# A change to a kernel

A Trainium2 kernel in Tile. Each change is traced through the code before it is run; then its result is given, and at the end why.

## The inputs

From the reference program:

~~~python
D_MODEL = 1024
BATCH = 1
SEQ = 1024
DEPTH = 2
CHUNK = 64
LEFT_CHUNKS = 8
BAND = LEFT_CHUNKS + 1
ATTN_HEAD_DIM = 64
ATTN_HEADS = D_MODEL // ATTN_HEAD_DIM
MAX_REL = 256
DN_HEAD_DIM = 128
DN_HEADS = D_MODEL // DN_HEAD_DIM
DN_WIDTH = DN_HEADS * DN_HEAD_DIM
CONV_K = 4
D_FF = 4 * D_MODEL
EPS = 1e-6
N_MIXERS = 2
N_ATTN_LAYERS = (DEPTH + 1) // 2
N_DN_LAYERS = DEPTH // 2
kernel_name = "hybrid_chunk_attn_gated_deltanet_encoder"
_drawn_inputs = setup_inputs
def setup_inputs(seed: int = 0) -> dict:
    key = jax.random.key(seed)
    ks = jax.random.split(key, 18)
    f32 = jnp.float32
    def nrm(k, shape, fan_in, gain=1.0):
        return jax.random.normal(k, shape, f32) * (gain * fan_in ** -0.5)
    def gains(k, shape):
        return 1.0 + 0.02 * jax.random.normal(k, shape, f32)
    NA, NB = N_ATTN_LAYERS, N_DN_LAYERS
    x = jax.random.normal(ks[0], (BATCH, SEQ, D_MODEL), f32)
    attn_norm = gains(ks[1], (NA, D_MODEL))
    attn_w_qkv = nrm(ks[2], (NA, D_MODEL, 3 * D_MODEL), D_MODEL)
    attn_rel_bias = 0.1 * jax.random.normal(ks[3], (NA, ATTN_HEADS, 2 * MAX_REL + 1), f32)
    attn_w_o = nrm(ks[4], (NA, D_MODEL, D_MODEL), D_MODEL)
    dn_norm = gains(ks[5], (NB, D_MODEL))
    dn_w_in = nrm(ks[6], (NB, D_MODEL, 4 * DN_WIDTH + 2 * DN_HEADS), D_MODEL)
    dn_conv_w = nrm(ks[7], (NB, CONV_K, 3 * DN_WIDTH), CONV_K)
    dn_a_log = jnp.log(jax.random.uniform(ks[8], (NB, DN_HEADS), f32, 1.0, 16.0))
    dt = jnp.exp(jax.random.uniform(ks[9], (NB, DN_HEADS), f32,
                                    math.log(1e-3), math.log(1e-1)))
    dn_dt_bias = dt + jnp.log(-jnp.expm1(-dt))
    dn_head_norm = gains(ks[10], (NB, DN_HEAD_DIM))
    dn_w_o = nrm(ks[11], (NB, DN_WIDTH, D_MODEL), DN_WIDTH)
    mlp_norm = gains(ks[12], (DEPTH, D_MODEL))
    mlp_w_up = nrm(ks[13], (DEPTH, D_MODEL, D_FF), D_MODEL)
    mlp_w_down = nrm(ks[14], (DEPTH, D_FF, D_MODEL), D_FF, gain=0.5)
    final_norm = gains(ks[15], (D_MODEL,))
    return {"x": x, "attn_norm": attn_norm, "attn_w_qkv": attn_w_qkv,
            "attn_rel_bias": attn_rel_bias, "attn_w_o": attn_w_o,
            "dn_norm": dn_norm, "dn_w_in": dn_w_in, "dn_conv_w": dn_conv_w,
            "dn_a_log": dn_a_log, "dn_dt_bias": dn_dt_bias, "dn_head_norm": dn_head_norm,
            "dn_w_o": dn_w_o, "mlp_norm": mlp_norm, "mlp_w_up": mlp_w_up,
            "mlp_w_down": mlp_w_down, "final_norm": final_norm}
def setup_inputs(seed=0):
    import zlib
    import numpy as np
    out = dict(_drawn_inputs(seed))
    spreads = {}
    factors = {'attn_norm': 8.0,
     'attn_rel_bias': 5.131,
     'dn_norm': 3.475,
     'dn_head_norm': 16.223,
     'mlp_norm': 3.303,
     'final_norm': 8.173}
    for name, (base, spread) in spreads.items():
        noise = np.random.default_rng([zlib.crc32(name.encode()), seed]).standard_normal(out[name].shape)
        drawn = base * np.exp(spread * noise) if base else spread * noise
        out[name] = __import__('jax').numpy.asarray(drawn.astype(out[name].dtype))
    for name, factor in factors.items():
        out[name] = (out[name] * factor).astype(out[name].dtype)
    return out
~~~

## The kernel

This version passes the check below. Parts that the changes do not touch are left out, as marked.

~~~python
from contextlib import ExitStack
import concourse.bass as bass
import concourse.tile as tile
from concourse import mybir
from concourse.masks import make_identity
F32 = mybir.dt.float32
F32R = mybir.dt.float32r
I32 = mybir.dt.int32
AF = mybir.ActivationFunctionType
ALU = mybir.AluOpType
AX = mybir.AxisListType
PSUM = bass.MemoryType.PSUM
DRAM = bass.MemoryType.DRAM
P = 128
D = 1024
S = 1024
KT = D // P
HB = 512
BIG = 1.0e30
# ... lines 20 to 24 left out
SUMS = ("t1", "t2", "t3", "t4")
RAWS = ("11", "21", "22")
RAW = ((0, 0), (1, 0), (1, 1))
NAMES = ("11", "t2", "21", "t3", "t1", "t4", "22")
PRIORITY = {"dn_scans": 0, "dn_decays": 2, "dn_blocks": 3, "dn_solves": 0.5, "dn_inverses": 2,
            "dn_prep_values": 4, "dn_prep_queries": 5, "dn_loads": 2, "dn_outs": 7}
LATE = {5: 2, 6: 1, 7: 0}
ATT = (3, 2, 0.5, 1, 1, 0.7, 0.6)
RINGS = {"pt": 2, "po": 2, "sp": 1, "pr": 6, "bias": 3, "thi": 4, "tlo": 3, "oh": 1, "ot": 2}
ENGINES = {"dn_solves": ("vector",), "dn_decays": ("scalar",)}
POOLED = ()
def wide(col, p, n):
    return col.rearrange("p (q o) -> p q o", o=1).broadcast_to([p, col.shape[-1], n])
class Paced:
    def __init__(self, gens, slots):
        self.gens, self.slots = list(gens), slots
        self.total, self.done, self.at, self.n = sum(n for _, n in gens), 0, 0, len(gens)
    def step(self):
        while self.gens:
# ... lines 44 to 46 left out
            self.gens.pop(0)
# ... lines 48 to 56 left out
    def __init__(self, first, tags, second):
        self.first, self.tags, self.second = first, tags, second
    def tile(self, *args, tag, **more):
        return (self.first if tag in self.tags else self.second).tile(*args, tag=tag, **more)
ORD0 = (0, 1, 4, 6, 3, 5, 7, 2)
ORD1 = (1, 0, 3, 2, 5, 4, 7, 6)
# ... lines 63 to 69 stand in the diff
        self.end, self.by, self.table = 0.0, None, None
    @property
    def now(self):
        return self.at["tensor"]
    def load(self, engines):
        return max(self.at[e] for e in engines) - self.now
    def cost(self, engine, op, args, more):
# ... lines 77 to 94 left out
        t = 0.1 + n / 1220 + 0.09 * any(hasattr(more.get(x), "shape") for x in ("scale", "bias"))
        for f, table in ((AF.Exp, 0), (AF.Silu, 1)):
# ... lines 97 to 100 left out
    def spend(self, engine, op, args, more):
# ... lines 102 to 104 left out
        elif self.by == "vector" and (self.cost(engine, op, args, more) < 0.3 or op == "tensor_reduce"):
            start += G["c_small"]
        self.at[engine] = start + self.cost(engine, op, args, more)
        self.end, self.by = max(self.end, self.at[engine] + (G["c_pe"] if engine == "tensor" else G["c_other"])), engine
# ... lines 109 to 130 left out
class Task:
    def __init__(self, priority, steps):
        self.priority, self.steps, self.ready = priority, steps, 0.0
        self.engines = ENGINES.get(steps.__name__, ("vector", "scalar"))
class Ring:
# ... lines 136 to 140 left out
    def take(self):
        if len(self.held) == self.n:
            self.held.pop(0)
        self.held.append([self.new(), None])
# ... lines 145 to 149 left out
class Spare(Ring):
# ... lines 151 to 153 left out
    def take(self):
        spare = self.spare is not None and len(self.held) == self.n - 1
        if len(self.held) == self.n:
            spare = self.held.pop(0)[0] is self.spare
        self.held.append([self.spare if spare else self.new(), None])
# ... lines 159 to 165 left out
    def add(self, spare):
        self.n += 1
        self.spare = spare
class Trunk:
    def __init__(self, ctx, tc, a, phases=5):
# ... lines 171 to 176 left out
        self.dr = ctx.enter_context(tc.tile_pool(name="dr", bufs=1, space=DRAM))
# ... lines 178 to 220 left out
    def products(self, ps, hi, lo, rhs, h, k0=0, k1=KT):
# ... lines 222 to 231 left out
    def rsqrt_steps(self, v, n, who=""):
        nc = self.nc
        sm = self.d1 if who else self.sm
# ... lines 235 to 256 left out
        ps = aux()
# ... lines 258 to 269 left out
        ps = self.aux()
# ... lines 271 to 277 left out
    def row_bcast(self, col, dst, aux):
        nc = self.nc
        ps = aux()
        n = col.shape[-1]
        for t in range(n):
            c = col[:, t : t + 1].broadcast_to([P, P])
# ... lines 284 to 348 left out
    def final_norm(self, out):
# ... lines 350 to 357 left out
        def rest(xs, c, order, scaled, room=(), bank=None):
# ... lines 359 to 368 left out
            if not R:
                R.append(self.new_R())
# ... lines 371 to 390 left out
    def prep_up(self, xs, which, pool, xpool, spill):
# ... lines 392 to 399 left out
        def tile_done(k):
# ... lines 401 to 410 left out
            if k < 4:
# ... lines 412 to 415 left out
                t1.append(x0)
                yield
                return
            b12, d1 = xs[k - 4][:, HB:], t1[k - 4]
            nc.vector.scalar_tensor_tensor(b12, x1, w, b12, ALU.mult, ALU.subtract)
            t3.append(b12)
# ... lines 422 to 424 left out
            nc.vector.scalar_tensor_tensor(y1, x1, w, d1, ALU.mult, ALU.subtract)
            t2.append(y1)
            yield
            nc.vector.scalar_tensor_tensor(y0, x0, w, y1, ALU.mult, ALU.subtract)
            t4.append(y0)
# ... lines 430 to 470 left out
    def attention(self):
        nc, tc, a = self.nc, self.tc, self.a
        self.od = self.dr.tile([KT, P, S], F32, name="od")
        with ExitStack() as es:
# ... lines 475 to 482 left out
            for h in range(2):
# ... lines 484 to 486 left out
                if h == 0:
                    early.append(self.load_w(a["w_qkv"][0]))
# ... lines 489 to 492 left out
            self.begin({
                "acc": Ring(2, self.bank), "nt": Ring(3, self.nt), "pt": Ring(RINGS["pt"], ring("pt")),
                "po": Ring(RINGS["po"], ring("po")), "sp": Ring(RINGS["sp"], ring("sp", 2 * HB)),
                "pr": Ring(RINGS["pr"], ring("pr", 640, pb)), "bias": Ring(RINGS["bias"], ring("bias", 640, pb)),
# ... lines 497 to 514 left out
    def attn_jobs(self):
        jobs = []
        for p in range(KT):
            late = [(c, p, (1,)) for n, c in enumerate("kqv") if n >= LATE.get(p, 3)]
            soon = [(c, p + 1, (0,) if n >= LATE.get(p + 1, 3) else (0, 1)) for n, c in enumerate("kqv") if p + 1 < KT]
            jobs.append(late + soon)
        return jobs
    def attn_run(self, banks):
        nc = self.nc
        jobs = [j for l in [[("k", 0, (0, 1))]] + self.attn_jobs() for j in l]
        full = max(n for n, (c, p, halves) in enumerate(jobs) if 0 in halves)
# ... lines 526 to 533 left out
        def weights(n):
# ... lines 535 to 543 left out
            self.mark("panel", n)
# ... lines 545 to 549 left out
        self.add(G["abias"], self.attn_biases())
        self.add(G["att0"], self.attn_fronts())
        self.add(G["att1"], self.attn_backs())
        self.add(G["att2"], self.attn_values())
        self.queue = []
        for h in range(2):
            for c, r, ps in zip("vq", ("acc", "pt"), banks):
                self.add(G["att3"], self.attn_evac(c, 0, h, ps[h], r))
        for n, (c, p, halves) in enumerate(jobs):
            while n and ("panel", n) not in self.done:
                self.idle()
            hi, lo = panel.pop(n)
            if n + 1 < len(jobs):
                self.add(G["aw"], weights(n + 1))
            if c == "o":
                needs = [[("reload", 0, k)] for k in range(KT - 1)]
                needs.append([("out", KT - 1, hd, t) for hd in range(2) for t in (0, 2)])
                self.out_ahead(p, hi, lo, needs)
                continue
            for h in halves:
                ps = self.dense_bank()
                for k in range(KT):
                    xh, xl = self.arhs[k][h]
                    for m, (w, x) in enumerate(((hi, xh), (hi, xl), (lo, xh))):
                        nc.tensor.matmul(ps, w[:, k], x, start=(k == m == 0), stop=(k == KT - 1 and m == 2))
                        self.turn()
                self.add(G["att3"], self.attn_evac(c, p, h, ps, "acc"))
            if n == full:
                self.add(G["arl"], self.attn_reload())
            if n == len(jobs) - 3:
                self.mark("dense")
        self.finish_tasks()
        return self.orhs
    def out_ahead(self, m, hi, lo, needs):
        ps = self.dense_bank()
        for k in range(KT):
# ... lines 586 to 588 left out
            for n, (w, x) in enumerate(((hi, xh), (hi, xl), (lo, xh))):
# ... lines 590 to 592 left out
    def place(self, c, p, hd=0):
        key = c, p, hd
        if key not in self.heads:
            pool = self.pp[p % 2]
            if c == "V":
                self.heads[key] = pool.tile([P, S // P, 2, P], F32R, name=self.nm("V"), tag="V", bufs=1)
            else:
                self.heads[key] = pool.tile([P, S], F32R, name=self.nm(c), tag=c)
        return self.heads[key]
    def attn_evac(self, c, p, h, ps, ring):
# ... lines 603 to 620 left out
        elif c == "k":
# ... lines 622 to 631 left out
            yield from self.sleep(G["sl_kdup"])
        else:
            V = self.place("V", p)
# ... lines 635 to 646 left out
        self.mark(c, p, h)
# ... lines 648 to 653 left out
    def attn_biases(self):
        nc = self.nc
        for head in range(2 * KT):
            b = yield from self.take("bias")
            nc.sync.dma_start(b, self.a["rel"][head])
            yield from self.sleep(G["sl_bias"])
            nc.scalar.activation(b, b, AF.Copy, scale=-1.0)
            yield
            nc.vector.memset(b[0:64, 576:640], BIG)
            nc.vector.memset(b[64:128, 0:64], BIG)
            self.heads["bias", head] = b
            self.mark("bias", head)
            yield
    def attn_fronts(self):
        nc = self.nc
        tiles = [(n, *g, i) for n, g in enumerate(self.attn_groups()) for i in range(2)]
        last = {(p, hd): (n, i) for n, p, hd, t0, i in tiles}
        self.probs = {}
        for n, p, hd, t0, i in tiles:
            u = t0 // 4
            for need in (("bias", 2 * p + hd), ("k", p, 0), ("k", p, u), ("q", p, u)):
# ... lines 675 to 688 left out
            self.add(G["att4"], self.attn_front(n, p, hd, i, size, w, sp2, sp, pr, k0, last[p, hd] == (n, i)))
            yield
    def attn_front(self, n, p, hd, i, size, w, sp2, sp, pr, k0, last):
        nc = self.nc
        yield from self.sleep(G["sl_front"])
# ... lines 694 to 696 left out
        b = self.heads["bias", 2 * p + hd]
# ... lines 698 to 700 left out
        if last:
            self.give("bias", b)
            if hd:
                self.mark("fronts", p)
        yield
        sm = self.sm.tile([P, 1], F32, name=self.nm("sx"), tag="sx", bufs=5)
        nc.scalar.activation(pr[:, :size], pr[:, :size], AF.Exp, bias=m, scale=-1.0, accum_out=sm)
# ... lines 708 to 712 left out
        self.probs.setdefault(n, []).append((pr, k0))
        self.mark("front", n, i)
    def attn_backs(self):
        nc = self.nc
        for n, (p, hd, t0) in enumerate(self.attn_groups()):
            for i in range(2):
                yield from self.until("front", n, i)
            probs = self.probs.pop(n)
            kts = list(range(max(0, t0 - 4), t0 + 2))
            chunks = [kts[i : i + 2] for i in range(0, len(kts), 2)]
            for ci, ch in enumerate(chunks):
# ... lines 724 to 727 left out
                for kt, qs in blocks:
                    use.append((kt, qs, c))
# ... lines 730 to 736 left out
                self.add(G["att5"], self.attn_split(n, p, hd, t0, ci, last, use, pt, c))
# ... lines 738 to 749 left out
    def attn_values(self):
        nc = self.nc
        for n, (p, hd, t0) in enumerate(self.attn_groups()):
# ... lines 753 to 755 left out
            while not last:
                yield from self.until("chunk", n, ci)
                use, thi, tlo, last = self.heads.pop(("chunk", n, ci))
                V = self.place("V", p)
# ... lines 760 to 928 left out
    def combine(self, n, g, mp, gt, first):
        nc = self.nc
        t = {z: mp.tile([P, S], F32, name=self.nm("c"), tag=f"x{4 * (n % 2) + k}") for k, z in enumerate(SUMS)}
# ... lines 932 to 964 left out
    def first_up_weights(self, i, ap, ex, A, more):
        w0 = [ex.tile([P, KT, P], F32R, name=self.nm("w" + z), tag=f"x{n}") for n, z in enumerate(("hi", "lo"))]
# ... lines 967 to 974 left out
        A["s1"], A["s2"], A["s3"] = (
            [ap.tile([P, 4, P], F32R, name=self.nm("a" + z), tag=f"a{3 + 2 * m + y}")
             for y, z in enumerate(("hi", "lo"))] for m in range(3))
# ... lines 978 to 1005 left out
    def up(self, i, ops, ap, mp, pp, gr, gt, finish, A, second, first, tail):
# ... lines 1007 to 1009 left out
        def put(m, h, c, t=None):
            s = slice(h * HB, (h + 1) * HB)
            g = room.pop(0)
            room.append(g)
# ... lines 1014 to 1024 left out
        for n in range(last + 1):
# ... lines 1026 to 1031 left out
            Y, Z = (pp.tile([P, HB], F32, name=self.nm(z), tag=z) for z in "yz")
# ... lines 1033 to 1040 left out
            def beside(bit, *steps):
                if (G["u_first"] if n == 0 else G["u_second"] if n == 1 else G["u_last"] if n == last else G["u_other"]) >> bit & 1:
# ... lines 1043 to 1047 left out
            def add(k, ps):
                nc.vector.tensor_tensor(keep[k], ps, keep[k], ALU.add)
            self.block_product(Y, A["11"], ops["11"], True, False)
            beside(0, lambda: next(rest, None), lambda: copied("p1", Y))
            if n == 0:
# ... lines 1053 to 1056 left out
                V = self.bank()
# ... lines 1058 to 1183 left out
    def first_rows(self, mp, gr, gt, ops):
# ... lines 1185 to 1188 left out
        def load(*names):
# ... lines 1190 to 1196 left out
        load("t1", "t2")
        yield
        load("t3")
# ... lines 1200 to 1206 left out
        load("t4")
        yield
    def late_sums(self, mp, gr, gt):
# ... lines 1210 to 1214 left out
        for n in (last - 2, last - 1):
            r = u[:, :HB], s[:, :HB], s[:, HB:], u[:, HB:]
            for k, x in enumerate(r):
# ... lines 1218 to 1221 left out
            for k, (t, x, y) in enumerate(((r11, r12, r11), (r12, r22, r12), (r22, r22, r11), (r21, r21, r22))):
# ... lines 1223 to 1225 left out
            for z, t in zip(("t1", "t3", "t2", "t4"), (r11, r12, r22, r21)):
# ... lines 1227 to 1233 left out
                for k, x in enumerate((h, t)):
# ... lines 1235 to 1241 left out
    def rows(self, hx, gr, gt, b, ops):
        for j in range(2):
            n = 2 * b + j
            r = {}
            for k, name in enumerate(RAWS):
# ... lines 1247 to 1249 left out
            for k, name in enumerate(RAWS):
# ... lines 1251 to 1256 left out
            for k, name in enumerate(SUMS):
# ... lines 1258 to 1261 left out
    def down(self, i, hx, mq, xs, late, gr, gt, ops, first, after, ahead, norm):
        nc = self.nc
        units = [(b, u) for b in range(8) for u in range(4)]
        def add(x, y):
            nc.vector.tensor_tensor(x, y, x, ALU.add)
# ... lines 1267 to 1269 left out
        def step():
            at[0] += 1
            early = not part and (G["m_order"] >> (at[0] - 1) % 14) & 1
# ... lines 1273 to 1276 left out
            if part:
# ... lines 1278 to 1280 left out
                if ready:
                    x, k, h = ready.pop(0)
                    d = part(x, k, h)
                    next(d)
                    doing.append(d)
# ... lines 1286 to 1289 left out
        for n, (b, u) in enumerate(units):
# ... lines 1291 to 1304 left out
            Y, Z = (mq.tile([P, HB], F32, name=self.nm(z), tag=z) for z in "yz")
            def slot(ps, l, r, first, last, x, k=None, h=None):
# ... lines 1307 to 1309 left out
                if part and k is not None:
                    ready.append((x, 2 * u + k, h))
# ... lines 1312 to 1336 left out
    def down_end(self, i, hx, mq, xs, B, A, W, part, norm):
        order = [(c, p, slice(0, HB)) for c, p in
                 "a1 ax a6 b1 a7 bx a4 b6 c1 b7 cx b4 c6 d1 c7 d6 c4 d7 dx d4 a5 b5 c5 d5".split()]
# ... lines 1340 to 1351 left out
        half, odd = (1, 4, 6, 3, 5, 7), (1, 3, 5, 7)
        room = [x.bitcast(F32).rearrange("p (k c) -> p k c", k=2) for t in ("10", "41", "51", "01")
                for x in self.part(self.hp, t)]
        norms = [norm(xs, slice(0, HB), ORD0, half), norm(xs, slice(HB, HB + HB // 2), ORD1, odd, room[:4], self.sqt),
                 norm(xs, slice(HB + HB // 2, S), ORD1, odd, room[4:])]
        for n, (c, p, t) in enumerate(order):
# ... lines 1358 to 1366 left out
            for what_next in BESIDE.get(n, "sa"):
                if what_next in "012":
                    next(norms[int(what_next)])
                elif what_next == "o":
                    for k in odd:
# ... lines 1372 to 1378 left out
                elif what_next == "o":
                    k = odd[n - 24]
# ... lines 1381 to 1400 left out
    def block(self, i, rhs, x, w, which, after, done=None, ahead=iter(()), norm=None):
# ... lines 1402 to 1405 left out
        with tc.tile_pool(name=f"xa{i}", bufs=1) as xa, tc.tile_pool(name=f"xb{i}", bufs=1) as xb, \
                tc.tile_pool(name=f"hx{i}", bufs=1) as hx, tc.tile_pool(name=f"ex{i}", bufs=1) as ex, \
                tc.tile_pool(name=f"mb{i}", bufs=1, space=PSUM) as self.ap, \
                tc.tile_pool(name=f"yz{i}", bufs=2, space=PSUM) as yz:
# ... lines 1410 to 1452 left out
    def deltanet(self, rhs, finish):
        tc = self.tc
        with ExitStack() as es:
# ... lines 1456 to 1459 left out
            self.d1 = es.enter_context(tc.tile_pool(name="d1", bufs=1))
            self.db = es.enter_context(tc.tile_pool(name="db", bufs=2))
# ... lines 1462 to 1472 left out
    def begin(self, rings):
        self.rings, self.heads, self.done, self.tasks = rings, {}, {}, []
# ... lines 1475 to 1489 left out
    def add(self, priority, steps):
        self.tasks.append(Task(priority, steps))
        self.tasks.sort(key=lambda t: t.priority)
    def turn(self):
        c = self.clock
        for t in list(self.tasks):
            limit = (G["dload"] if ("values", 0) in self.done else G["dload0"]) if self.rings.get("s1") else G["load"]
            if t.ready <= c.now and (t.priority < 1 or c.load(t.engines) < limit):
# ... lines 1498 to 1508 left out
    def mark(self, *key):
        self.done[key] = self.clock.end
    def until(self, *key):
        while self.done.get(key, 1e9) > self.clock.now:
            yield
    def sleep(self, t):
        t += self.clock.now
        while self.clock.now < t:
            yield
# ... lines 1518 to 1565 left out
            yield from weights(0)
        self.panel, self.weights, self.fetch = panel, weights, fetch
        return first()
    def dn_run(self):
        nc = self.nc
        self.og = self.dr.tile([8, P, S], F32, name="og")
        jobs, panel, weights = self.jobs, self.panel, self.weights
        gates = self.dn_gates()
        next(gates)
        for odd in range(2):
            self.add(G["dn_decays"], self.dn_decays(odd))
            self.add(G["dn_scans"] + odd / 10, self.dn_scans(odd))
        for task in (self.dn_loads, self.dn_blocks, self.dn_solves, self.dn_prep_values,
                     self.dn_prep_queries, self.dn_inverses, self.dn_outs):
            self.add(G[task.__name__], task())
        self.dn_ab()
        next(self.finish)
        self.clock.step()
        for n, (c, h) in enumerate(jobs):
            while n and n - 1 not in self.ready_at:
                self.idle()
            hi, lo = panel.pop(n)
            if n + 1 < len(jobs):
                self.add(G["dw"], self.weights_marked(n + 1))
            if c == "o":
                self.mark("dense")
                self.out_ahead(h, hi, lo, [[("reload", 0, k)] for k in range(KT)])
                continue
            for half in range(2):
                ps = self.dense_bank()
                if n == len(jobs) - 3 and half:
                    self.add(G["drl"], self.dn_reload())
                for k in range(KT):
                    xh, xl = self.drhs[k][half]
                    for m, (w, x) in enumerate(((hi, xh), (hi, xl), (lo, xh))):
# ... lines 1601 to 1604 left out
                if n == half == 0:
                    self.R = next(self.finish)
                    self.dn_ab_out()
                    self.add(G["dgates"], gates)
                self.add(G["devac"], self.dn_evac(c, h, half, ps))
# ... lines 1610 to 1619 left out
    def whole(self, tag):
        return self.dq.tile([P, S], F32, name=self.nm(tag), tag=tag)
    def bcast(self, dst, row):
        self.nc.sync.dma_start(dst, row.rearrange("(o n) -> o n", o=1).broadcast_to([P, S]))
    def dn_gates(self):
        nc, a, rhs = self.nc, self.a, self.drhs
        d1, db = self.d1, self.db
        NQ = 64
        self.convw = d1.tile([P, 24, 4], F32, name="convw")
        nc.sync.dma_start(self.convw, a["conv_w"])
        self.hnorm = d1.tile([P, 1], F32, name="hnorm")
        nc.sync.dma_start(self.hnorm, a["head_norm"])
        gk = d1.tile([NQ, 2], F32, name="gk")
        nc.sync.dma_start(gk, a["gk"])
        self.rk = d1.tile([P, 8, 8], F32, name="rk")
# ... lines 1635 to 1638 left out
        d1.tile([P, 16], F32, name="room3")
        self.Zh = []
        for n in range(3):
            z = d1.tile([P, 8, P], F32, name=f"Zh{n}")
            nc.gpsimd.memset(z, 0.0)
            self.Zh.append(z)
        self.X = d1.tile([P, 8, 64], F32, name="X")
        nc.gpsimd.memset(self.X[0:32, :, 32:64], 0.0)
        self.qks = [d1.tile([P, 8, P], F32, name=f"qk{n}") for n in range(2)]
        yield
        abd = self.abd
        room = [self.whole(t).rearrange("p (n t) -> p n t", t=P) for t in ("kbg", "qT")]
        used = []
        def t64(name):
            used.append(name)
            return room[(len(used) - 1) // 8][:NQ, (len(used) - 1) % 8]
        av, bv = t64("av"), t64("bv")
        nc.sync.dma_start(av, abd[0:8].rearrange("h (p t) -> (h p) t", t=P))
# ... lines 1657 to 1666 stand in the diff
        x, y, z, z2, pz, be = t64("gx"), t64("gy"), t64("gz"), t64("gz2"), t64("gp"), t64("be")
        nc.vector.tensor_scalar(x, av, gk[:, 1:2], None, ALU.add)
        nc.vector.scalar_tensor_tensor(y, x, -1.0, x, ALU.mult, ALU.max)
        nc.scalar.activation(be, bv, AF.Exp, scale=-1.0)
        nc.scalar.activation(y, y, AF.Exp, scale=-1.0)
        yield
        yield
# ... lines 1674 to 1692 stand in the diff
        nc.vector.tensor_tensor(ed, gc[:, P - 1 : P].broadcast_to([NQ, P]), gc, ALU.subtract)
        nc.scalar.activation(ed, ed, AF.Exp)
        yield
        nc.vector.tensor_scalar(ng, gc, -1.0, None, ALU.mult)
        nc.vector.tensor_scalar(be, be, 1.0, None, ALU.add)
        nc.vector.reciprocal(be, be)
        nc.vector.tensor_scalar(nb, be, -1.0, None, ALU.mult)
        rows = self.dr.tile([3, NQ, P], F32, name="grows")
        for n, t in enumerate((gc, nb, eg)):
# ... lines 1702 to 1704 left out
        gl = self.gl = d1.tile([P, 8, 8], F32, name="gl")
        gld = self.dr.tile([NQ, 1], F32, name="gld")
        nc.sync.dma_start(gld, eg[:, P - 1 : P])
        nc.sync.dma_start(
            gl.rearrange("p h c -> p (h c)"),
            gld.rearrange("q e -> (q e)").rearrange("(o n) -> o n", o=1).broadcast_to([P, NQ]))
        self.decay = self.dr.tile([8, P, 8, P], F32, name="decay")
        self.mark("rows")
# ... lines 1713 to 1718 stand in the diff
            nc.tensor.transpose(ps[:, n].rearrange("p h q -> p (h q)"), t, self.ident[:NQ, :NQ])
        yield
        self.cols = d1.tile([P, 4, 8, 8], F32, name="gcols")
        nc.vector.tensor_copy(self.cols, ps)
        self.give("tp", tp)
        self.mark("cols")
        yield from self.until("u", 0)
        self.add(G["dkeys"], self.dn_prep_keys())
    def dn_ab(self):
        self.abp = [self.rings["acc"].take(), self.rings["tp"].take()]
        for h, ps in enumerate(self.abp):
            for k in range(KT):
                for n, x in enumerate(self.drhs[k][h]):
# ... lines 1732 to 1734 left out
        for ps, t in zip(self.abp, self.abt):
            self.nc.scalar.activation(t[:16], ps[32:48], AF.Copy)
    def dn_ab_out(self):
        nc = self.nc
        ab = self.whole("vT")[:16]
        self.abd = self.dr.tile([16, S], F32, name="abd")
        for h, (ps, t) in enumerate(zip(self.abp, self.abt)):
            c = slice(h * HB, (h + 1) * HB)
            nc.vector.tensor_tensor(ab[:, c], ps[:16], t[:16], ALU.add)
            self.give(("acc", "tp")[h], ps)
            nc.vector.tensor_tensor(ab[:, c], ab[:, c], self.R[:16, c], ALU.mult)
        nc.sync.dma_start(self.abd, ab)
    def dn_loads(self):
        yield from self.until("rows")
        for h in range(8):
            if h >= 2:
                yield from self.until("u", h - 2)
            d = self.heads["load", h] = self.whole(("row", "vT")[h % 2])
            self.bcast(d, self.grow[0, h])
            yield from self.sleep(G["sl_load"])
            self.mark("load", h)
    def dn_decays(self, odd):
        nc = self.nc
        yield from self.until("rows")
        for h in range(odd, 8, 2):
            yield from self.until("load", h)
            if h < 2:
# ... lines 1762 to 1772 stand in the diff
            nc.scalar.dma_start(self.decay[h], v)
            yield
            self.heads["de", h] = d
            self.mark("de", h)
            yield
    def dn_room(self, c, h):
        if (c, h) == ("v", 0):
            return [("u", 7)]
        if c == "k" and h >= 4:
            return [("u", h - 4)]
        if c in "qv" and h:
            return [(c, "used", h - 1)]
        return []
    def dn_out_of(self, c, h):
        if c == "k":
            if h % 4 < 2:
# ... lines 1789 to 1794 left out
        return self.whole(c + "T")
    def dn_evac(self, c, h, half, ps):
        nc = self.nc
        s = slice(half * HB, (half + 1) * HB)
        if c == "z":
            if half == 0:
# ... lines 1801 to 1804 left out
                self.heads[c, h] = self.dn_out_of(c, h)
            while (c, h) not in self.heads:
                yield
            t = self.heads[c, h][:, s]
# ... lines 1809 to 1812 left out
        else:
# ... lines 1814 to 1842 left out
            if half == 0:
                for need in self.dn_room(c, h):
                    yield from self.until(*need)
                self.heads[c, h] = self.dn_out_of(c, h)
            while (c, h) not in self.heads:
                yield
            nc.scalar.activation(self.heads[c, h][:, s], y, AF.Silu)
            self.give("cy", yt)
            self.silu_at = self.clock.at["scalar"]
        if half == 1:
            self.mark(c, h)
# ... lines 1854 to 1867 left out
    def rsqrt_few(self, v, n, who):
        for k, _ in enumerate(self.rsqrt_steps(v, n, who)):
            if k % 3 == 1:
                yield
    def dn_blocks(self):
        nc, db = self.nc, self.db
        for h in range(8):
            yield from self.until("k", h)
            k = self.heads.pop(("k", h))
            nc.scalar.dma_start(self.kd[h], k)
            yield from self.until("de", h)
            dc = self.heads.pop(("de", h))
            U = db.tile([P, 8, P], F32, name=self.nm("U"), tag="kd")
            for q in range(2):
# ... lines 1882 to 1886 left out
                nc.vector.tensor_tensor(
                    U[:, 4 * q : 4 * q + 4].rearrange("p q t -> p (q t)"), ps, dc[:, q * HB : (q + 1) * HB], ALU.mult)
# ... lines 1889 to 1898 left out
            self.mark("u", h)
            yield
    def dn_solves(self):
        nc, db = self.nc, self.db
        for g in range(2):
            fu = (self.dq, db)[g].tile([P, 32, 32], F32, name=self.nm("fu"), tag=("kbg", "zT")[g])
            zz = self.zz.rearrange("p b n -> p (b n)")
            Z = zz.rearrange("p (c i) -> p c i", i=32)
# ... lines 1907 to 1921 left out
            yield from self.sleep(begin + G["sl_solve"] - self.clock.now)
# ... lines 1923 to 1927 left out
            nc.vector.transpose(self.rk[:, 4 * g : 4 * g + 4].rearrange("p h q -> p (h q)"), rt)
            self.mark("rk", g)
            yield
            nc.vector.tensor_tensor(nb, nb, rt, ALU.mult)
            nc.vector.tensor_tensor(
                fu, fu, nb.rearrange("p (o i) -> p o i", o=1).broadcast_to([P, 32, 32]), ALU.mult)
            yield
            nc.vector.tensor_tensor(
                fu, fu, rt.rearrange("p (j o) -> p j o", o=1).broadcast_to([P, 32, 32]), ALU.mult)
            yield
            tmp = self.np.tile([P, S], F32, name=self.nm("ft"), tag="ssum")
            for j in range(31):
# ... lines 1940 to 1942 left out
                nc.vector.tensor_tensor(
                    t, Z[:, 0 : j + 1, j : j + 1].broadcast_to(shape), fu[:, j : j + 1, j + 1 :].broadcast_to(shape),
# ... lines 1945 to 1961 left out
            self.mark("solve", g)
# ... lines 1963 to 1966 left out
    def dn_inverse(self, h):
        nc, db = self.nc, self.db
        Z = self.Zh[h % 3]
# ... lines 1970 to 1976 left out
        nc.vector.scalar_tensor_tensor(nbr, self.rk[:, h], -1.0, self.cols[:, 1, h], ALU.mult, ALU.mult)
        yield from self.sleep(G["sl_u12"])
        for e in range(2):
            r = slice(64 * e, 64 * e + 32)
            nc.gpsimd.tensor_tensor(U12[r], U12[r], wide(self.rk[r, h], 32, 32), ALU.mult)
        nc.gpsimd.tensor_tensor(U34[0:64], U34[0:64], wide(self.rk[0:64, h], 64, 64), ALU.mult)
# ... lines 1983 to 1992 left out
        yield from self.sleep(G["sl_inv"] if h % 4 == 0 else G["sl_inv2"])
        yield
        tp = yield from self.take("tp")
        ps = tp[:, :256].rearrange("p (q t) -> p q t", t=32)
# ... lines 1997 to 2003 left out
        for e in range(2):
            o = slice(64 * e + 32, 64 * e + 64)
            nc.vector.tensor_tensor(hT[o], ps[o], wide(nbr[o], 32, 32), ALU.mult)
# ... lines 2007 to 2009 left out
        ps = tp[:, :256].rearrange("p (q t) -> p q t", t=32)
# ... lines 2011 to 2027 left out
        ps = tp.rearrange("p (q t) -> p q t", t=64)
# ... lines 2029 to 2032 left out
        nc.vector.tensor_tensor(U34[o], ps[o], wide(nbr[o], 64, 64), ALU.mult)
# ... lines 2034 to 2036 left out
        ps = tp.rearrange("p (q t) -> p q t", t=64)
# ... lines 2038 to 2045 left out
        ps = tp.rearrange("p (q t) -> p q t", t=P)
# ... lines 2047 to 2051 left out
    def dn_inverses(self):
        for h in range(8):
            yield from self.until("rk", h // 4)
            yield from self.dn_inverse(h)
            self.mark("inverse", h)
    def dn_prep_keys(self):
        nc, db, cols = self.nc, self.db, self.cols
        self.heads["bg"] = self.d1.tile([P, 8, 8], F32, name="bg")
        for h in range(8):
# ... lines 2061 to 2064 left out
            WQ = self.heads["WQ", h] = db.tile([P, 8, 2, P], F32, name=self.nm("WQ"), tag="WQ")
            nc.sync.dma_start(WQ[:, :, 0], self.kd[h].rearrange("p (q t) -> p q t", t=P))
            self.mark("kn", h)
            yield from self.until("rk", h // 4)
            ck = self.sm.tile([P, 2, 8], F32, name=self.nm("ck"), tag="ck")[:, 0]
            nc.vector.tensor_tensor(ck, cols[:, 3, h], self.rk[:, h], ALU.mult)
            nc.vector.scalar_tensor_tensor(
                self.heads["bg"][:, h], cols[:, 2, h], -1.0, self.rk[:, h], ALU.mult, ALU.mult)
            if h == 0:
                yield from self.until("solve", 0)
            yield from self.sleep(G["sl_keys"])
            kd = db.tile([P, 8, P], F32, name=self.nm("kd"), tag="kd")
            for q in range(2):
# ... lines 2078 to 2083 left out
                nc.vector.tensor_tensor(kd[:, s], ps, wide(ck[:, s], P, P), ALU.mult)
                self.give("tp", tp)
                yield
            self.heads["kk", h] = kd
            self.mark("keys", h)
    def dn_prep_queries(self):
        nc, db = self.nc, self.db
        for h in range(8):
            yield from self.until("q", h)
            qT = self.heads.pop(("q", h))
            dc = self.whole("dc").rearrange("p (q t) -> p q t", t=P)
            nc.sync.dma_start(dc, self.decay[h])
            if h == 0:
                yield from self.until("u", 6)
            row = self.whole("row")
            self.bcast(row, self.grow[2, h])
            v = self.d1.tile([P, 8], F32, name=self.nm("lv"), tag="lvq", bufs=4)
# ... lines 2101 to 2107 stand in the diff
            WQ = self.heads["WQ", h]
            qk = self.qks[h % 2]
            for q in range(2):
                s = slice(4 * q, 4 * q + 4)
                tp = yield from self.take("tp")
                ps = tp.rearrange("p (q t) -> p q t", t=P)
                for t in range(4):
# ... lines 2115 to 2121 stand in the diff
                WQ[:, :, 1], qT.rearrange("p (q t) -> p q t", t=P), row.rearrange("p (q t) -> p q t", t=P), ALU.mult)
            self.heads["qq", h] = WQ, qk
            self.mark("queries", h)
            self.mark("q", "used", h)
            yield
    def dn_prep_values(self):
        nc, db = self.nc, self.db
        for h in range(8):
            yield from self.until("v", h)
            cols = self.cols
            vT, Z = self.heads.pop(("v", h)), self.Zh[h % 3]
# ... lines 2133 to 2135 left out
            for q in range(2):
                s = slice(4 * q, 4 * q + 4)
                tp, ps = yield from self.to_tokens(vT, q)
                nc.vector.tensor_tensor(vb[:, s], ps, wide(cols[:, 1, h, s], P, P), ALU.mult)
                self.give("tp", tp)
                yield
            self.mark("v", "used", h)
            for key in ("inverse", "keys", "queries"):
                yield from self.until(key, h)
            kd = self.heads.pop(("kk", h))
            WQ, qk = self.heads.pop(("qq", h))
            self.heads[h] = vb, WQ, qk, kd, Z
            self.mark("values", h)
            yield
    def dn_scans(self, odd):
        nc, db = self.nc, self.db
        for h in range(odd, 8, 2):
            yield from self.until("values", h)
            vb, WQ, qk, kd, Z = self.heads.pop(h)
            if h:
                yield from self.until(*(("solve", 1) if h == 1 else ("out", h - 2)))
            o = self.heads["o", h] = db.tile([P, 8, P], F32, name=self.nm("o"), tag="o")
            st = None
            for p in range(8):
                r = vb[:, p]
                ps = yield from self.take("s1")
                if st is not None:
# ... lines 2163 to 2167 left out
                    r = db.tile([P, P], F32, name=self.nm("r"), tag=f"r{odd}")
                    nc.vector.scalar_tensor_tensor(
                        r, ps[:, 0], self.heads["bg"][:, h, p : p + 1], vb[:, p], ALU.mult, ALU.add)
# ... lines 2171 to 2174 left out
                vn = db.tile([P, P], F32, name=self.nm("vn"), tag=f"vn{odd}")
# ... lines 2176 to 2182 left out
                nc.tensor.matmul(ps[:, 1], qk[:, p], vn, start=st is None, stop=True, skip_group_check=True)
                self.clock.end = ready
                yield
                if p < 7:
                    nst = db.tile([P, P], F32, name=self.nm("st"), tag=f"st{odd}")
# ... lines 2188 to 2200 left out
            self.mark("scan", h)
            yield
    def dn_outs(self):
        for h in range(8):
# ... lines 2205 to 2212 left out
            self.mark("out", h)
    def dn_out(self, h, q0, q1):
        nc = self.nc
        o = self.heads["o", h]
        v, w = (self.sm.tile([P, 8], F32, name=self.nm("ov"), tag=t) for t in ("ov", "ow"))
        eq = self.heads["eq", h]
# ... lines 2219 to 2233 left out
        if h < 7:
            nc.gpsimd.tensor_tensor(o, o, wide(ro, P, P), ALU.mult)
        else:
            nc.vector.tensor_tensor(o[:, s], o[:, s], wide(ro, P, P), ALU.mult)
        yield
        yield from self.until("z", h)
        zT = self.heads["z", h]
        for q in range(q0, q1):
# ... lines 2242 to 2250 left out
            else:
# ... lines 2252 to 2258 left out
                self.mark("reload", q, h)
            yield
    def dn_reload(self):
        todo = [(q, k) for q in range(2) for k in range(7)]
        ts = {}
        for n in range(len(todo) + 2):
# ... lines 2265 to 2270 left out
            if n >= 2:
                yield from self.sleep(G["sl_drl"])
                q, k = todo[n - 2]
                if k == 0:
# ... lines 2275 to 2277 left out
                    self.mark("place", q)
                hi, lo = self.orhs[k][q]
                ring, t = ts.pop(n - 2)
# ... lines 2281 to 2284 left out
                self.mark("reload", q, k)
    def run(self, out, phases=5):
# ... lines 2287 to 2303 left out
        def after():
            part, rest = self.final_norm(out)
            end.append(rest)
            return part
        self.block(1, rhs, xd, self.a["w_od"], 3, after, norm=lambda *a: end[0](*a))
    def load_x(self, pool, src, which=range(KT)):
        xs = []
        for k in which:
            x = pool.tile([P, S], F32, name=self.nm("x"), tag=f"x{k}")
            self.nc.sync.dma_start(x, src[k])
            xs.append(x)
# ... lines 2315 to 2356 left out
~~~

## The check

Each version is built for the chip and then run in the instruction-level simulator with its race detector on. The run must end, and the outputs must be finite and agree with the reference within bounds. A version can fail by a data race, a semaphore race, a deadlock, NaN or inf, wrong values, a read of memory that it has not written, or a refusal by the build. The simulator fills memory that was never written with NaN and refuses most reads of bytes that still belong to an earlier tile. Tile gives a tile its slot at its first write; tiles of one tag take their slots in the order in which the code first writes them, while other ready work may be reordered; a deadlock over slots is found when the kernel is built. The race detector takes semaphore waits and drains, with what follows from them, as order. Queue order serves between TensorE's matmuls and transposes, except in the row-tile case below; on another engine it does not order a compute instruction's write after an earlier compute instruction's read, whatever the distance. It also counts as data races, when nothing orders them, two engines on one PSUM bank and 32-partition quadrant, reads included; two matmuls from different row tiles of one tiling mode into one bank and quadrant; and two Pool instructions in which different Q7 cores both read or both write the same 16 partitions, the cores being counted from each operand's start partition. A wait on an engine's compute instruction covers its earlier compute instructions. Most reads of SBUF or PSUM bytes last written under another tensor's name are refused, padding included.

## Change 1, to the kernel above

~~~diff
--- before.py
+++ after.py
@@ -63,7 +63,7 @@
 BESIDE = {18: "as", 19: "as", 20: "ash", 21: "as00h", 22: "0" * 9 + "ash", 23: "0ash", 24: "0as000", 25: "as0h", 26: "as", 27: "xas0", 28: "as",
           29: "as", 30: "as", 31: "aso1"}
 TAIL = "0111s2" + "1" * 8 + "2" * 10 + "20" + "1" * 8 + "2" * 8
-G = {'u_first':64,'u_second':1,'u_other':0,'u_last':0, 'm_order': 8, 'load': 2.0, 'dload': 2.0, 'dload0': 2.0, 'att0': 3, 'att1': 2, 'att2': 0.5, 'att3': 1, 'att4': 1, 'att5': 0.7, 'att6': 0.6, 'abias': 5, 'aw': 6, 'arl': 4, 'dn_scans': 0, 'dn_decays': 2, 'dn_blocks': 3, 'dn_solves': 0.5, 'dn_inverses': 2, 'dn_prep_values': 4, 'dn_prep_queries': 5, 'dn_loads': 2, 'dn_outs': 7, 'dw': 8, 'drl': 6, 'dgates': 0.5, 'devac': 1, 'dkeys': 4, 'sl_gates': 5.1, 'sl_load': 3.2, 'sl_solve': 9.0, 'sl_inv': 5.0, 'sl_inv2': 3.0, 'sl_u12': 3.0, 'sl_keys': 2.6, 'sl_bias': 3.0, 'sl_kdup': 2.5, 'sl_front': 0.3, 'sl_split': 0.3, 'sl_out': 0.3, 'sl_od': 2.5, 'sl_arl': 1.0, 'sl_drl': 1.0, 'c_pe': 0.3, 'c_other': 0.15, 'c_small': 0.12}
+G = {'u_first':64,'u_second':1,'u_other':0,'u_last':0, 'm_order': 8, 'load': 2.0, 'dload': 2.0, 'dload0': 2.0, 'att0': 3, 'att1': 2, 'att2': 0.5, 'att3': 1, 'att4': 1, 'att5': 0.7, 'att6': 0.6, 'abias': 5, 'aw': 6, 'arl': 4, 'dn_scans': 0, 'dn_decays': 2, 'dn_blocks': 3, 'dn_solves': 0.5, 'dn_inverses': 2, 'dn_prep_values': 4, 'dn_prep_queries': 5, 'dn_loads': 2, 'dn_outs': 7, 'dw': 8, 'drl': 6, 'dgates': 0.5, 'devac': 1, 'dkeys': 4, 'sl_gates': 5.1, 'sl_load': 3.2, 'sl_solve': 9.0, 'sl_inv': 5.0, 'sl_inv2': 3.0, 'sl_u12': 3.0, 'sl_keys': 2.6, 'sl_bias': 3.0, 'sl_kdup': 2.5, 'sl_front': 0.3, 'sl_split': 0.3, 'sl_out': 0.3, 'sl_od': 2.5, 'sl_arl': 1.0, 'sl_drl': 1.0, 'sl_cols': 2.0, 'c_pe': 0.3, 'c_other': 0.15, 'c_small': 0.12}
 class Clock:
     def __init__(self):
         self.at = {"tensor": 0.0, "vector": 0.0, "scalar": 0.0, "gpsimd": 0.0}
@@ -1657,10 +1657,7 @@
         nc.sync.dma_start(bv, abd[8:16].rearrange("h (p t) -> (h p) t", t=P))
         d1.tile([P, 24], F32, name="room4")
         nea = d1.tile([NQ, 1], F32, name="nea")
-        mask = d1.tile([P, P], F32, name="mask")
-        nc.gpsimd.memset(mask, 0.0)
-        nc.gpsimd.affine_select(mask, mask, [[1, P]], ALU.is_ge, -BIG, base=0, channel_multiplier=-1)
-        self.mask = mask
+        d1.tile([P, P], F32, name="room5", tag="room5")
         yield
         yield from self.sleep(G["sl_gates"])
         nc.scalar.activation(nea, gk[:, 0:1], AF.Exp)
@@ -1674,19 +1671,25 @@
         nc.vector.tensor_scalar(z, y, 2.0, None, ALU.add)
         nc.vector.reciprocal(z, z)
         nc.vector.tensor_tensor(z, z, y, ALU.mult)
+        yield
         nc.vector.tensor_tensor(z2, z, z, ALU.mult)
         nc.vector.tensor_scalar(pz, z2, 1.0 / 17.0, None, ALU.mult)
         for n in (15, 13, 11, 9, 7, 5, 3):
             nc.vector.scalar_tensor_tensor(pz, pz, 1.0 / n, z2, ALU.add, ALU.mult)
+            if n in (11, 5):
+                yield
         nc.vector.scalar_tensor_tensor(pz, pz, 1.0, z, ALU.add, ALU.mult)
         nc.vector.tensor_scalar(x, x, 0.0, None, ALU.max)
         nc.vector.scalar_tensor_tensor(x, pz, 2.0, x, ALU.mult, ALU.add)
         nc.vector.tensor_scalar(x, x, nea, -1.0, ALU.mult, ALU.mult)
+        yield
         g0, g1 = x, y
         for s in (1, 2, 4, 8, 16, 32, 64):
             nc.vector.tensor_copy(g1[:, :s], g0[:, :s])
             nc.vector.tensor_tensor(g1[:, s:], g0[:, s:], g0[:, : P - s], ALU.add)
             g0, g1 = g1, g0
+            if s in (4, 32):
+                yield
         gc = g0
         eg, ed, bg, ng, nb = t64("eg"), t64("ed"), t64("bg"), t64("ng"), t64("nb")
         nc.scalar.activation(eg, gc, AF.Exp)
@@ -1713,6 +1716,7 @@
         yield
         nc.vector.tensor_tensor(bg, be, eg, ALU.mult)
         yield
+        yield from self.sleep(G["sl_cols"])
         tp = yield from self.take("tp")
         ps = tp[:, :256].rearrange("p (n h q) -> p n h q", n=4, h=8)
         for n, t in enumerate((ng, be, bg, ed)):
@@ -1762,11 +1766,6 @@
                 yield from self.until("cols")
             d = self.heads.pop(("load", h))
             v = d.rearrange("p (q t) -> p q t", t=P)
-            for q in range(2):
-                u = v[:, 4 * q : 4 * q + 4]
-                nc.gpsimd.tensor_tensor(
-                    u, u, self.mask.rearrange("p (o t) -> p o t", o=1).broadcast_to([P, 4, P]), ALU.add)
-                yield
             for p in range(8):
                 nc.scalar.activation(v[:, p], v[:, p], AF.Exp, bias=self.cols[:, 0, h, p : p + 1])
             yield
@@ -2101,7 +2100,7 @@
             yield from self.l2_sums(qT, 128.0 * EPS, v)
             self.heads["eq", h] = v
             yield from self.until("rk", h // 4)
-            nc.gpsimd.tensor_tensor(dc, dc, wide(self.rk[:, h], P, P), ALU.mult)
+            nc.gpsimd.affine_select(dc, dc, [[0, 8], [1, P]], ALU.is_ge, 0.0, base=0, channel_multiplier=-1)
             yield
             yield from self.until("kn", h)
             yield from self.sleep(G["sl_keys"])
@@ -2115,7 +2114,10 @@
                     c = slice((4 * q + t) * P, (4 * q + t + 1) * P)
                     nc.tensor.matmul(ps[:, t], WQ[:, 4 * q + t, 0], qT[:, c], start=True, stop=True)
                 yield
-                nc.vector.tensor_tensor(qk[:, s], ps, dc[:, s], ALU.mult)
+                for t in range(4):
+                    n = 4 * q + t
+                    nc.vector.scalar_tensor_tensor(
+                        qk[:, n], ps[:, t], self.rk[:, h, n : n + 1], dc[:, n], ALU.mult, ALU.mult)
                 self.give("tp", tp)
                 yield
             nc.gpsimd.tensor_tensor(
~~~

### Trace

1. The hunks in order.
- Hunk 1 adds `'sl_cols': 2.0` to `G`, a pacing constant.
- Hunk 2 drops the `mask` tile of `d1`, its memset and its `affine_select`, and puts an unwritten tile `room5` of the same shape in its place.
- Hunk 3 adds `yield`s inside the softplus series and the prefix sum of `dn_gates`. No operand changes.
- Hunk 4 adds `sleep(G["sl_cols"])` before `take("tp")` and the transposes that make `self.cols`.
- Hunk 5 removes the two GpSimd adds of `self.mask` onto `v` in `dn_decays`. The eight `Exp` activations now act on the unmasked row.
- Hunk 6 replaces the GpSimd multiply of `dc` by `rk` in `dn_prep_queries` with an `affine_select` on `dc`, fill 0.0.
- Hunk 7 replaces one `tensor_tensor` per `q` with four `scalar_tensor_tensor`, reading PSUM `ps[:, t]`, the pointer scalar `self.rk[:, h, n : n + 1]` and `dc[:, n]`, writing `qk[:, n]`.

2. Hunks 1 and 2. The key `sl_cols` is defined and used once. The printed readers of `self.mask` were only the adds that hunk 5 removes. `room5` is never written or read, like `room3` and `room4` beside it, and Tile gives a slot only at a first write. Space in `d1` does not grow. No read of `room5` exists to be refused.

3. Hunks 3 and 4. Does the extra pacing break the borrowing of the tags `kbg` and `qT`? `room = [self.whole(t)... for t in ("kbg", "qT")]` is taken after the first `yield`, and `av`, `bv` are written at once by DMA, in the same place as before. The second room tile is first written at the ninth `t64` name, `eg`, which now comes five yields later in emission. A competing `qT` tile comes from `dn_out_of("q", h)`; the order of `jobs` is left out. The delay in hunk 4 holds no ring slot, since the sleep stands before `take("tp")`. Two readers of `cols` are gated directly: `dn_decays` by `until("cols")` for `h < 2`, and `dn_prep_keys` is added after `mark("cols")`. These hunks shift emission only.

4. What the `Exp` of `dn_decays` computes. `d` is loaded by `self.bcast(d, self.grow[0, h])`, and row 0 of `(gc, nb, eg)` is `gc`. So `v[i, p, t] = gc[h, p, t]` on every partition `i`. The bias `self.cols[:, 0, h, p]` is the transpose of `ng = -gc`, so partition `i` gets `-gc[h, p, i]`. The result is `exp(gc[t] - gc[i])` within a block of 128 tokens. `gc` is the prefix sum of `x = -softplus(a + dt_bias) * nea`, each term negative, so `gc` falls along the block. For `t >= i` the exponent is at most 0. For `t < i` it is positive and equals the sum of `|g|` over `i - t` tokens.

5. What the removed mask did. The old `affine_select` kept 0.0 where `t - i >= 0` and filled `-BIG` elsewhere. Added before the `Exp`, it made every `t < i` entry `exp(-1e30) = 0`. Hunk 5 takes that away, so the positive exponents of step 4 are now evaluated.

6. How large do they get? `dn_norm` is scaled by 3.475 and `dn_w_in` has variance 1/1024 over 1024 inputs, so `a` has a spread of about 3.475. `dt_bias` is the inverse softplus of `dt` in 0.001 to 0.1, that is about -6.9 to -2.25. With a bias of -6.9 the mean softplus is roughly 0.05, with -4.6 roughly 0.2, with -2.25 roughly 0.65. `nea = exp(a_log)` is uniform in 1 to 16. The fp32 exponential overflows above about 88.7, which over 127 tokens needs a mean `|g|` of 0.7. A middle head, `nea = 8` and bias -4.6, has mean `|g|` about 1.6, and the corner `i = 127, t = 0` has exponent about 200. Overflow begins near `i - t = 55`. A head with `nea = 12` and bias -3 has about 5 per token and overflows from `i - t` near 18. Only a head with both small `nea` and small `dt` stays finite. With eight heads and eight blocks each, `inf` in `v` is close to certain.

7. Where the `inf` goes first. `nc.scalar.dma_start(self.decay[h], v)` stores it to DRAM, and `self.heads["de", h] = d` hands the same tile to `dn_blocks`. There `U = ps * dc` is formed over both halves with `dc` now unmasked. Entries with `t < i` were exactly 0 before. They are now `inf` of either sign, or a huge finite number. The diff adds no masking on this path. The lines that pick parts of `U` for `fu`, `U12` and `U34` are left out. The printed lines show `fu` as whole 32 by 32 blocks, scaled in full by `nb` and `rt`, while the solve loop reads only `fu[:, j : j + 1, j + 1 :]`, the part beyond the diagonal. `U12` and `U34` by name are blocks above the diagonal. The solve may therefore never consume the bad triangle, but non-finite values stand in `v`, `decay`, `U` and, for fast-decaying heads, `fu`.

8. Hunk 6. The pattern `[[0, 8], [1, P]]` with `channel_multiplier=-1` gives `t - i` for each of the 8 blocks of `dc`, shape `[128, 8, 128]`, and keeps `t >= i`, the same predicate as the old mask. The fill 0.0 is a select, not a product, so it replaces `inf` on the query path. The operand is SBUF, legal for GpSimd. Input and output start at partition 0, so each Q7 core keeps its own 16 partitions. `dc` is written by the DMA from `self.decay[h]` before it, as for the old multiply. This closes the query path only.

9. Hunk 7. For `q = 0`, `n` runs 0 to 3; for `q = 1`, 4 to 7, in range for `qk`, `dc` and `rk[:, h]`. The value is `(ps * rk) * dc`, the old product reordered. One tensor input lies in PSUM, which the Trainium skill, page "PSUM — Partial Sum Buffer", allows. `dc` and the scalar both start at partition 0. All four matmuls into the bank are emitted before the four reads, and `give("tp", tp)` follows them. `until("rk", h // 4)` still precedes the read of `rk`. With `dc` zeroed below the diagonal the product is finite.

10. Weighing. No race, refusal or unwritten read follows from the printed lines. A slot cycle from the later `eg` write is possible but not shown. The overflow of step 6 does not depend on the schedule and is met at the `Exp` in `dn_decays`, then carried to `decay` and `U`. The final outputs could stay finite if every reader of `U` avoids the lower triangle, so a pass remains possible. The check also counts `inf` on the way, and this is the first fault the lines show. The forecast is `inf` from the unmasked exponential.

Verdict before the run: it produces NaN or inf (chance of passing: 25 in 100).

### Result

The version produced NaN or inf.

~~~text
NonfiniteError: dt.float32@row_2751_12611_set:[[1024, 128], [1, 128]]_acted has 2622 nonfinite elements, 16.00341796875%
~~~

## Trying a fix

Step 6 found it. The name `row` is the tag of `whole("row")`, so an even head; `[[1024, 128], [1, 128]]` is one block `v[:, p]`, and 2622 of its 16384 elements are 16.003%. The repair must remove the positive exponents before the `Exp`, which also keeps `U` triangular.

~~~diff
--- before.py
+++ after.py
@@ -1767,4 +1767,6 @@
             d = self.heads.pop(("load", h))
             v = d.rearrange("p (q t) -> p q t", t=P)
+            nc.gpsimd.affine_select(v, v, [[0, 8], [1, P]], ALU.is_ge, -BIG, base=0, channel_multiplier=-1)
+            yield
             for p in range(8):
                 nc.scalar.activation(v[:, p], v[:, p], AF.Exp, bias=self.cols[:, 0, h, p : p + 1])
~~~

The select puts `-BIG` wherever `t < i`, so the `Exp` gives 0 there and at most 1 elsewhere. `decay` and `U` regain their earlier values without a mask tile or adds. The later select on `dc` then rewrites zeros with zeros, and the fused `rk` product stays. No space is added. What remains is a changed emission order or slot order, or a later fault that the early stop may have hidden; all seem unlikely. Chance of passing: 86 in 100.

The patched version passed the check.

The run confirms that selecting `-BIG` before the `Exp` cures the fault; the patched version was not run on a chip. "which also keeps `U` triangular" holds for that fill, not for removing positive exponents in general, since a clamp at 0 would leave ones. The patch gives up taking `dn_decays` off GpSimd and leaves the select on `dc` redundant. The other hunks passed together; no run tested one alone.

## Why change 1 failed

The rule is fp32 range: an `Exp` above about 88.7 gives inf, as step 6 states. That a nonfinite activation result stops the run comes from the message; a later select in `dc` does not count. Before the change, the add of `self.mask` protected the line. A chip would probably also overflow (not run); whether outputs suffer depends on left-out readers of `U`, so harm is unsettled.

The trace in hindsight. Steps 5 and 6 decided it. Step 6's estimate, overflow "near `i - t = 55`" for a middle head, gives 73·74/2 = 2701 entries, close to the reported count. Three side statements were wrong, none of them deciding: hunk 3 adds six yields before `eg` is written, not the five of step 3, and step 6's "Only a head with both small `nea` and small `dt` stays finite" is too narrow, since by its own figures bias -6.9 with `nea = 8` gives a mean `|g|` of about 0.4, under 0.7. Step 7's "`inf` of either sign, or a huge finite number" is too wide for the entries with `t < i`: just below the diagonal the factor is `exp` of one token's `|g|`, which is often moderate. Step 3 rested on the left-out order of `jobs`, step 7 on left-out readers of `U`. The first run settles that the slot cycle raised in step 10 did not occur, since the build succeeded, and that inf in an activation's result stops the run whatever the outputs would hold. The patched version zeroes the triangle again, so its pass does not tell whether a reader of `U` depends on those zeros, and step 7's doubt stays open.

To carry over. When a change moves a mask from before an `Exp` to after it, bound the exponent on the newly unmasked entries with the input scales; a positive sum above about 88.7 gives inf at the activation itself, whatever select follows.
